# Hybrid GLA and sliding-window block: scratch layout, value and output buffering, and activation prefetch

A Trainium2 kernel in raw Bass for eight cores, reviewed for correctness before it was run.

## The reference

~~~python
import math
import jax, jax.numpy as jnp
from jax import lax
import numpy as np
D_MODEL = 2048
BATCH = 4
SEQ = 4096
DEPTH = 1
D_MIX = D_MODEL
D_GLA = D_MIX // 2
D_SWA = D_MIX - D_GLA
GLA_HEADS = 4
GLA_DK = D_GLA // 2 // GLA_HEADS
GLA_DV = D_GLA // GLA_HEADS
GLA_KW = GLA_HEADS * GLA_DK
GATE_RANK = 16
GATE_TAU = 16.0
GLA_CHUNK = 64
SWA_HEAD_DIM = 64
SWA_Q_HEADS = D_SWA // SWA_HEAD_DIM
SWA_KV_HEADS = 2
SWA_GROUP = SWA_Q_HEADS // SWA_KV_HEADS
SWA_KVW = SWA_KV_HEADS * SWA_HEAD_DIM
WINDOW = 128
D_FF = 4 * D_MODEL
SPLITS = (GLA_KW, GLA_KW, D_GLA, D_GLA, GATE_RANK, D_SWA, SWA_KVW, SWA_KVW)
D_IN = sum(SPLITS)
ALPHA = (2 * DEPTH) ** 0.25
BETA = (8 * DEPTH) ** -0.25
LN_EPS = 1e-5
RMS_EPS = 1e-5
kernel_name = "hybrid_gla_swa_sink_deepnorm"
def split_points():
    pts, acc = [], 0
    for s in SPLITS[:-1]:
        acc += s
        pts.append(acc)
    return pts
def layer_norm(x, g, b):
    xf = x.astype(jnp.float32)
    mu = jnp.mean(xf, axis=-1, keepdims=True)
    var = jnp.mean(jnp.square(xf - mu), axis=-1, keepdims=True)
    y = (xf - mu) * lax.rsqrt(var + LN_EPS) * g.astype(jnp.float32) + b.astype(jnp.float32)
    return y.astype(x.dtype)
def gla_mixer(q, k, v, gk, g_out, norm_w):
    B, S, H, dk = q.shape
    dv = v.shape[-1]
    C = GLA_CHUNK
    nc = S // C
    def to_chunks(t):
        return t.astype(jnp.float32).reshape(B, nc, C, H, t.shape[-1]).transpose(1, 0, 3, 2, 4)
    qc = to_chunks(q) * (dk ** -0.5)
    kc, vc, gc = to_chunks(k), to_chunks(v), to_chunks(gk)
    bc = jnp.cumsum(gc, axis=3)
    causal = jnp.tril(jnp.ones((C, C), dtype=bool))
    def step(state, inp):
        qb, kb, vb, bb = inp
        o_inter = jnp.einsum('bhcd,bhde->bhce', qb * jnp.exp(bb), state)
        diff = bb[:, :, :, None, :] - bb[:, :, None, :, :]
        decay = jnp.exp(jnp.where(causal[:, :, None], diff, -jnp.inf))
        attn = jnp.einsum('bhijd,bhjd->bhij', qb[:, :, :, None, :] * decay, kb)
        o_intra = jnp.einsum('bhij,bhje->bhie', attn, vb)
        b_last = bb[:, :, -1:, :]
        k_dec = kb * jnp.exp(b_last - bb)
        new_state = state * jnp.exp(b_last[:, :, 0, :, None]) + jnp.einsum('bhcd,bhce->bhde', k_dec, vb)
        return new_state, o_inter + o_intra
    state0 = jnp.zeros((B, H, dk, dv), jnp.float32)
    _, oc = lax.scan(step, state0, (qc, kc, vc, bc))
    o = oc.transpose(1, 0, 3, 2, 4).reshape(B, S, H, dv)
    o = o * lax.rsqrt(jnp.mean(jnp.square(o), axis=-1, keepdims=True) + RMS_EPS)
    o = o * norm_w.astype(jnp.float32) * jax.nn.silu(g_out.astype(jnp.float32))
    return o.reshape(B, S, H * dv).astype(q.dtype)
def swa_mixer(q, k, v, sinks):
    B, S, _, dh = q.shape
    W = WINDOW
    nb = S // W
    qb = q.astype(jnp.float32).reshape(B, nb, W, SWA_KV_HEADS, SWA_GROUP, dh)
    def band(t):
        tb = t.astype(jnp.float32).reshape(B, nb, W, SWA_KV_HEADS, dh)
        prev = jnp.concatenate([jnp.zeros_like(tb[:, :1]), tb[:, :-1]], axis=1)
        return jnp.concatenate([prev, tb], axis=2)
    kb, vb = band(k), band(v)
    s = jnp.einsum('bnqhgd,bnkhd->bnhgqk', qb, kb) * (dh ** -0.5)
    qi = jnp.arange(W)[:, None]
    kj = jnp.arange(2 * W)[None, :]
    in_window = (kj > qi) & (kj <= qi + W)
    blk = jnp.arange(nb)[:, None, None]
    valid = in_window[None] & ((blk > 0) | (kj[None] >= W))
    s = jnp.where(valid[None, :, None, None], s, -jnp.inf)
    sink = sinks.astype(jnp.float32).reshape(SWA_KV_HEADS, SWA_GROUP)[None, None, :, :, None, None]
    m = jnp.maximum(jnp.max(s, axis=-1, keepdims=True), sink)
    p = jnp.exp(s - m)
    denom = jnp.sum(p, axis=-1, keepdims=True) + jnp.exp(sink - m)
    o = jnp.einsum('bnhgqk,bnkhd->bnqhgd', p / denom, vb)
    return o.reshape(B, S, SWA_Q_HEADS * dh).astype(q.dtype)
def setup_inputs(seed: int = 0) -> dict:
    key = jax.random.key(seed)
    ks = jax.random.split(key, 12)
    f32 = jnp.float32
    x = jax.random.normal(ks[0], (BATCH, SEQ, D_MODEL), f32)
    col_scale = np.concatenate([np.full((s,), BETA if i in (2, 6, 7) else 1.0, np.float32)
                                for i, s in enumerate(SPLITS)])
    w_in = jax.random.normal(ks[1], (DEPTH, D_MODEL, D_IN), f32) * (D_MODEL ** -0.5) * jnp.asarray(col_scale)
    w_gk2 = jax.random.normal(ks[2], (DEPTH, GATE_RANK, GLA_KW), f32) * (GATE_RANK ** -0.5)
    b_gk = 0.1 * jax.random.normal(ks[3], (DEPTH, GLA_KW), f32)
    gla_norm_w = 1.0 + 0.02 * jax.random.normal(ks[4], (DEPTH, GLA_DV), f32)
    swa_sinks = 0.5 * jax.random.normal(ks[5], (DEPTH, SWA_Q_HEADS), f32)
    w_out = jax.random.normal(ks[6], (DEPTH, D_MIX, D_MODEL), f32) * (D_MIX ** -0.5) * BETA
    ln1_g = 1.0 + 0.02 * jax.random.normal(ks[7], (DEPTH, D_MODEL), f32)
    ln1_b = 0.02 * jax.random.normal(ks[8], (DEPTH, D_MODEL), f32)
    w_up = jax.random.normal(ks[9], (DEPTH, D_MODEL, D_FF), f32) * (D_MODEL ** -0.5)
    w_down = jax.random.normal(ks[10], (DEPTH, D_FF, D_MODEL), f32) * (D_FF ** -0.5) * BETA
    k2 = jax.random.split(ks[11], 2)
    ln2_g = 1.0 + 0.02 * jax.random.normal(k2[0], (DEPTH, D_MODEL), f32)
    ln2_b = 0.02 * jax.random.normal(k2[1], (DEPTH, D_MODEL), f32)
    return {"x": x, "w_in": w_in, "w_gk2": w_gk2, "b_gk": b_gk, "gla_norm_w": gla_norm_w,
            "swa_sinks": swa_sinks, "w_out": w_out, "ln1_g": ln1_g, "ln1_b": ln1_b,
            "w_up": w_up, "w_down": w_down, "ln2_g": ln2_g, "ln2_b": ln2_b}
def reference(x, w_in, w_gk2, b_gk, gla_norm_w, swa_sinks, w_out, ln1_g, ln1_b,
              w_up, w_down, ln2_g, ln2_b):
    B, S, _ = x.shape
    pts = split_points()
    for l in range(DEPTH):
        proj = jnp.einsum('bsd,de->bse', x, w_in[l])
        q_g, k_g, v_g, g_g, gk_lo, q_s, k_s, v_s = jnp.split(proj, pts, axis=-1)
        gk = jax.nn.log_sigmoid((jnp.einsum('bsr,rk->bsk', gk_lo, w_gk2[l]) + b_gk[l]).astype(jnp.float32)) / GATE_TAU
        gla_out = gla_mixer(q_g.reshape(B, S, GLA_HEADS, GLA_DK),
                            k_g.reshape(B, S, GLA_HEADS, GLA_DK),
                            v_g.reshape(B, S, GLA_HEADS, GLA_DV),
                            gk.reshape(B, S, GLA_HEADS, GLA_DK),
                            g_g.reshape(B, S, GLA_HEADS, GLA_DV),
                            gla_norm_w[l])
        swa_out = swa_mixer(q_s.reshape(B, S, SWA_Q_HEADS, SWA_HEAD_DIM),
                            k_s.reshape(B, S, SWA_KV_HEADS, SWA_HEAD_DIM),
                            v_s.reshape(B, S, SWA_KV_HEADS, SWA_HEAD_DIM),
                            swa_sinks[l])
        mix = jnp.einsum('bse,ed->bsd', jnp.concatenate([gla_out, swa_out], axis=-1), w_out[l])
        x = layer_norm(ALPHA * x + mix, ln1_g[l], ln1_b[l])
        hdn = jnp.square(jax.nn.relu(jnp.einsum('bsd,df->bsf', x, w_up[l])))
        ff = jnp.einsum('bsf,fd->bsd', hdn, w_down[l])
        x = layer_norm(ALPHA * x + ff, ln2_g[l], ln2_b[l])
    return x
~~~

## The kernel before

This version read memory that it had not written, or went out of bounds:

~~~text
RuntimeError: Attempt to read data for sbuf tensor xreg0 (id: 7) accessed memory that's uninitialized
~~~

~~~python
import contextlib
import numpy as np
import concourse.bass as bass
import concourse.mybir as mybir
from concourse.bass_utils import run_bass_kernel_spmd
F32 = mybir.dt.float32
BF16 = mybir.dt.bfloat16
AF = mybir.ActivationFunctionType
ALU = mybir.AluOpType
D = 2048
NTOK = 2048
NT = 1024
DFF = 8192
ALPHA = 2.0 ** 0.25
LN_EPS = 1e-5
RMS_EPS = 1e-5
WIN_COLS = 400 + 4 * 768 + 1024
RING = 16384
ENGS = ["pe", "act", "dve", "pool", "sp"]
class Tile:
    __slots__ = ("name", "w", "r")
    def __init__(self, name):
        self.name = name
        self.w = None
        self.r = {}
class Op:
    __slots__ = ("eng", "idx", "fn", "waits", "signal", "stream", "sval")
GRAIN = {"small": 4, "bnst": 96, "negcC": 32, "eC": 32}
class Prog:
    def __init__(self):
        self.ops = {e: [] for e in ENGS}
        self.waited = {e: {} for e in ENGS}
        self.streams = {}
        self.tiles = {}
        self.cache = {}
    def t(self, *key):
        tl = self.tiles.get(key)
        if tl is None:
            tl = Tile(key)
            self.tiles[key] = tl
        return tl
    def pieces(self, ap):
        if isinstance(ap, Tile):
            return [ap]
        name = ap.tensor.name
        if name.startswith("ps"):
            return [self.t(name)]
        dims = tuple((int(s), int(n)) for s, n in ap.ap)
        esz = mybir.dt.size(ap.dtype)
        key = (name, int(ap.offset), dims, esz)
        got = self.cache.get(key)
        if got is not None:
            return got
        grain = GRAIN.get(name, 512)
        off = int(ap.offset) % dims[0][0]
        free = [(s, n) for s, n in dims[1:] if n > 1 and s != 0]
        inner = (1, 1)
        if free:
            inner = free[-1]
            free = free[:-1]
        starts = [off]
        for s, n in free:
            starts = [b + s * i for b in starts for i in range(n)]
        span = (inner[1] - 1) * inner[0] + 1
        ids = set()
        for b in starts:
            ids.update(range(b * esz // grain, ((b + span) * esz - 1) // grain + 1))
        got = [self.t(name, i) for i in sorted(ids)]
        self.cache[key] = got
        return got
    def add(self, eng, fn, reads=(), writes=(), stream=None):
        op = Op()
        op.eng = eng
        op.fn = fn
        op.idx = len(self.ops[eng])
        op.signal = False
        op.stream = stream
        op.sval = None
        rt = [tl for ap in reads for tl in self.pieces(ap)]
        wt = [tl for ap in writes for tl in self.pieces(ap)]
        if stream is not None:
            self.streams[stream] = self.streams.get(stream, 0) + 1
            op.sval = 16 * self.streams[stream]
            wt.append(self.t("stream", stream))
        deps = []
        for tl in rt:
            if tl.w is not None:
                deps.append(tl.w)
        for tl in wt:
            if tl.w is not None:
                deps.append(tl.w)
            deps.extend(tl.r.values())
        best = {}
        for d in deps:
            if d.stream is not None:
                key = ("s", d.stream)
                val = d.sval
            else:
                if d.eng == eng and eng == "pe":
                    continue
                key = ("e", d.eng)
                val = d.idx
            if key not in best or val > best[key][0]:
                best[key] = (val, d)
        waits = []
        wd = self.waited[eng]
        for key, (val, d) in best.items():
            if val <= wd.get(key, -1):
                continue
            wd[key] = val
            waits.append(d)
            if d.stream is None:
                d.signal = True
        op.waits = waits
        rkey = ("s", stream) if stream is not None else ("e", eng)
        for tl in rt:
            tl.r[rkey] = op
        for tl in wt:
            tl.w = op
            tl.r = {}
        self.ops[eng].append(op)
        return op
    def emit(self, block, sems_eng, sems_stream):
        for e in ENGS:
            cnt = 0
            for op in self.ops[e]:
                if op.stream is None and op.signal:
                    cnt += 1
                    op.sval = cnt
        def run(h, e):
            for op in self.ops[e]:
                for d in op.waits:
                    sem = sems_stream[d.stream] if d.stream is not None else sems_eng[d.eng]
                    h.wait_ge(sem, d.sval)
                ins = op.fn(h)
                if op.stream is not None:
                    ins.then_inc(sems_stream[op.stream], 16)
                elif op.signal:
                    ins.then_inc(sems_eng[e], 1)
        block.tensor(lambda h: run(h, "pe"))
        block.scalar(lambda h: run(h, "act"))
        block.vector(lambda h: run(h, "dve"))
        block.gpsimd(lambda h: run(h, "pool"))
        block.sync(lambda h: run(h, "sp"))
def chain(*gens):
    for g in gens:
        yield from g
def advance(g):
    try:
        next(g)
        return True
    except StopIteration:
        return False
def drive(main, *lights):
    debt = [0.0 for _ in lights]
    while advance(main):
        for i, (g, rate) in enumerate(lights):
            debt[i] += rate
            while debt[i] >= 1.0:
                debt[i] -= 1.0
                if not advance(g):
                    debt[i] = -1e9
def build_program():
    nc = bass.Bass("TRN2", target_bir_lowering=False)
    def din(name, shape):
        return nc.dram_tensor(name, shape, F32, kind="ExternalInput").ap()
    x_own = din("x_own", [NTOK, D])
    xT_own = din("xT_own", [D, NTOK])
    xT_prev = din("xT_prev", [D, NTOK])
    w_in = din("w_in", [D, WIN_COLS])
    w_gk2 = din("w_gk2", [16, 512])
    b_gk = din("b_gk", [128, 4])
    normw = din("normw", [1, 256])
    sinks = din("sinks", [128, 8])
    w_out = din("w_out", [D, D])
    lnrow = din("lnrow", [4, D])
    w_up = din("w_up", [D, DFF])
    w_down = din("w_down", [DFF, D])
    masks = din("masks", [128, 4 * 128])
    scanpat = din("scanpat", [128, 512])
    ident_in = din("ident", [128, 128])
    y = nc.dram_tensor("y", [NTOK, D], F32, kind="ExternalOutput").ap()
    w_in_v = w_in.rearrange("(kc p) n -> p kc n", p=128)
    w_out_v = w_out.rearrange("(kc p) n -> p kc n", p=128)
    w_up_v = w_up.rearrange("(kc p) n -> p kc n", p=128)
    w_down_v = w_down.rearrange("(fc p) n -> p fc n", p=128)
    xT_own_v = xT_own.rearrange("(kc p) t -> p kc t", p=128)
    xT_prev_v = xT_prev.rearrange("(kc p) t -> p kc t", p=128)
    es = contextlib.ExitStack()
    with es:
        def sb(name, shape, dtype):
            return es.enter_context(nc.sbuf_tensor(name, shape, dtype))
        WR = sb("wring", [128, RING], BF16)
        XR = [sb(f"xreg{i}", [128, 16384], BF16) for i in range(2)]
        RA = sb("racc", [128, 32768], BF16)
        EX = sb("rext", [128, 8192], BF16)
        EY = sb("rexu", [128, 4096], BF16)
        ident_b = sb("ident_b", [128, 128], BF16)
        ones_b = sb("ones_b", [128, 64], BF16)
        masks_b = sb("masks_b", [128, 4, 128], BF16)
        pat_f = sb("pat_f", [128, 512], F32)
        wgk2_b = sb("wgk2_b", [16, 512], BF16)
        negb = sb("negb", [128, 4], F32)
        normw_bc = sb("normw_bc", [128, 256], F32)
        sinkexp = sb("sinkexp", [128, 8], F32)
        ksT = sb("ksT", [128, 2, 1152], BF16)
        vs = sb("vs", [128, 9, 128], BF16)
        tmpr_t = sb("tmpr", [128, 2, 512], F32)
        S_f = sb("S_f", [128, 4, 256], F32)
        S_b = sb("S_b", [128, 4, 256], BF16)
        negcC = sb("negcC", [128, 4, 8], F32)
        eC = sb("eC", [128, 4, 8], F32)
        small = sb("small", [128, 64], F32)
        bnst = sb("bnst", [128, 8, 4, 6], F32)
        ps = [es.enter_context(nc.psum_tensor(f"ps{i}", [128, 512], F32)) for i in range(8)]
        sems_eng = {e: es.enter_context(nc.semaphore(f"sem_{e}")) for e in ENGS}
        sems_stream = {}
        def f32v(reg, off, n):
            return reg[:, off:off + 2 * n].bitcast(F32)
        c_f = f32v(RA, 0, 4096).rearrange("p (h t) -> p h t", h=4)
        tmpf = [f32v(RA, 8192 + i * 1024, 512) for i in range(4)]
        ktT = [RA[:, 12288 + i * 1024: 12288 + (i + 1) * 1024] for i in range(2)]
        qtT = [RA[:, 14336 + i * 1024: 14336 + (i + 1) * 1024] for i in range(2)]
        kd_tok = [RA[:, 16384 + i * 1024: 16384 + (i + 1) * 1024].rearrange("p (t d) -> p t d", d=128) for i in range(2)]
        v_tok = RA[:, 18432:20480].rearrange("p (t e) -> p t e", e=256)
        gw = f32v(RA, 20480, 2048).rearrange("p (t e) -> p t e", e=256)
        qsT = [RA[:, 24576 + i * 4096: 24576 + (i + 1) * 4096].rearrange("p (c t) -> p c t", c=4) for i in range(2)]
        PT = [EX[:, i * 512:(i + 1) * 512] for i in range(8)]
        swtmp = [f32v(EX, 4096 + i * 1024, 512) for i in range(2)]
        kdT = [EX[:, 6144 + i * 512: 6144 + (i + 1) * 512] for i in range(2)]
        At4 = [EX[:, 7168 + i * 512: 7168 + (i + 1) * 512] for i in range(2)]
        gla_h = [EY[:, i * 2048:(i + 1) * 2048].rearrange("p (t e) -> p t e", e=256) for i in range(2)]
        gkloT = EY[0:16, 0:1024]
        junk = tmpr_t[:, 0, 0:128].bitcast(BF16)
        tmpr = [tmpr_t[:, i, :] for i in range(2)]
        x1b = [EY[:, i * 2048:(i + 1) * 2048] for i in range(2)]
        gbc = f32v(EX, 0, 2048)
        bbc = f32v(EX, 4096, 2048)
        XV = [XR[i][:, :].rearrange("p (k t) -> p k t", k=16) for i in range(2)]
        acc = [f32v(RA, t * 4096, 2048) for t in range(8)]
        def record(P, wplan):
            T = P.t
            wlog = []
            bank_ctr = [0]
            def next_bank():
                i = bank_ctr[0] % 8
                bank_ctr[0] += 1
                return ps[i]
            small_ctr = [0]
            def next_small(n=1):
                if n > 1 and small_ctr[0] % n:
                    small_ctr[0] += n - small_ctr[0] % n
                i = small_ctr[0] % 64
                small_ctr[0] += n
                return small[:, i:i + n]
            def mm(out, lhsT, rhs, start, stop):
                P.add("pe", lambda h: h.matmul(out, lhsT=lhsT, rhs=rhs, start=start, stop=stop), [lhsT, rhs], [out])
            def tr(out, in_):
                P.add("pe", lambda h: h.transpose(out, in_, ident_b[:]), [in_, ident_b[:]], [out])
            def act(out, in_, func, bias=None, scale=None, accum_out=None):
                kw = {}
                rd = [in_]
                wr = [out]
                if bias is not None:
                    kw["bias"] = bias
                    if not isinstance(bias, float):
                        rd.append(bias)
                if scale is not None:
                    kw["scale"] = scale
                    if not isinstance(scale, float):
                        rd.append(scale)
                if accum_out is not None:
                    kw["accum_out"] = accum_out
                    wr.append(accum_out)
                P.add("act", lambda h: h.activation(out, in_, func, **kw), rd, wr)
            def tt(out, in0, in1, op):
                P.add("dve", lambda h: h.tensor_tensor(out, in0, in1, op), [in0, in1], [out])
            def ts(out, in0, s1, s2, op0, op1):
                rd = [in0] + [s for s in (s1, s2) if s is not None and not isinstance(s, float)]
                P.add("dve", lambda h: h.tensor_scalar(out, in0, s1, s2, op0, op1), rd, [out])
            def stt(out, in0, scalar, in1, op0, op1):
                rd = [in0, in1] + ([] if isinstance(scalar, float) else [scalar])
                P.add("dve", lambda h: h.scalar_tensor_tensor(out, in0, scalar, in1, op0, op1), rd, [out])
            def cp(eng, out, in_):
                if eng == "act":
                    P.add("act", lambda h: h.copy(out, in_), [in_], [out])
                else:
                    P.add(eng, lambda h: h.tensor_copy(out, in_), [in_], [out])
            def memset(out, v):
                P.add("dve", lambda h: h.memset(out, v), [], [out])
            def dma(q, stream, out, in_, reads, writes):
                P.add(q, lambda h: h.dma_start(out=out, in_=in_), reads, writes, stream=stream)
            walloc = []
            wrel = set()
            wissued = [0]
            def alloc_w(j):
                while len(walloc) <= j:
                    _, nk, ncols = wplan[len(walloc)]
                    n = nk * ncols
                    lo = walloc[-1][1] if walloc else 0
                    if n == RING // 2:
                        lo = -(-lo // n) * n
                    if lo + n > RING:
                        lo = 0
                    walloc.append((lo, lo + n))
                return walloc[j]
            def w_view(lo, nk, ncols):
                return WR[:, lo:lo + nk * ncols].rearrange("p (k n) -> p k n", n=ncols)
            def issue_w():
                while wissued[0] < len(wplan):
                    j = wissued[0]
                    lo, hi = alloc_w(j)
                    if any(i not in wrel and walloc[i][0] < hi and lo < walloc[i][1] for i in range(max(0, j - 8), j)):
                        break
                    src_ap, nk, ncols = wplan[j]
                    out = w_view(lo, nk, ncols)
                    dma("pool", f"w{j % 6}", out, src_ap, [], [out])
                    wissued[0] += 1
            def load_w(src_ap, nk, ncols):
                i = len(wlog)
                wlog.append((src_ap, nk, ncols))
                if wplan is None:
                    return i, w_view(0, nk, ncols)
                issue_w()
                assert wissued[0] > i
                return i, w_view(alloc_w(i)[0], nk, ncols)
            def release_w(i):
                if wplan is not None:
                    wrel.add(i)
                    issue_w()
            xq = []
            def queue_xT(src_v, pi, reg):
                for half in range(2):
                    for kg in range(4):
                        c0 = pi * NT + half * 512
                        out = XV[reg][:, kg * 4:(kg + 1) * 4, half * 512:(half + 1) * 512]
                        xq.append((f"x{half * 4 + kg}", out, src_v[:, kg * 4:(kg + 1) * 4, c0:c0 + 512]))
            def issue_x(n):
                for _ in range(min(n, len(xq))):
                    s, out, in_ = xq.pop(0)
                    dma("pool", s, out, in_, [], [out])
            queue_xT(xT_prev_v, 0, 0)
            issue_x(4)
            dma("pool", "c0", wgk2_b[:], w_gk2, [], [wgk2_b[:]])
            dma("pool", "c1", ident_b[:], ident_in, [], [ident_b[:]])
            dma("sp", "c2", negb[:], b_gk, [], [negb[:]])
            dma("sp", "c3", pat_f[:], scanpat, [], [pat_f[:]])
            dma("sp", "c4", normw_bc[:], normw.partition_broadcast(128), [], [normw_bc[:]])
            dma("sp", "c5", sinkexp[:], sinks, [], [sinkexp[:]])
            memset(S_f[:], 0.0)
            memset(S_b[:], 0.0)
            memset(ones_b[:], 1.0)
            memset(ksT[:], 0.0)
            memset(vs[:], 0.0)
            ts(negb[:], negb[:], -1.0, None, ALU.mult, ALU.bypass)
            def do_pass(p):
                full = p >= 2
                pi = p % 2
                first_own = p == 2
                tok0 = pi * NT
                xT = XV[p % 2]
                mixT = XV[(p + 1) % 2]
                def proj_fm(wv, c0, m, half, bk):
                    for kc in range(16):
                        mm(bk[0:m, :], wv[:, kc, c0:c0 + m], xT[:, kc, half * 512:(half + 1) * 512], kc == 0, kc == 15)
                def proj_tm(wv, c0, n, t, out_ap):
                    for kc in range(16):
                        mm(out_ap, xT[:, kc, t * 128:(t + 1) * 128], wv[:, kc, c0:c0 + n], kc == 0, kc == 15)
                def misc():
                    wi, wv = load_w(w_in_v[:, :, 0:400], 16, 400)
                    for half in range(2):
                        bk = next_bank()
                        proj_fm(wv, 384, 16, half, bk)
                        cp("act", gkloT[:, half * 512:(half + 1) * 512], bk[0:16, :])
                        yield
                        if full:
                            for g in range(2):
                                bk = next_bank()
                                proj_fm(wv, g * 128, 128, half, bk)
                                cp("act", ksT[:, g, 128 + half * 512: 128 + (half + 1) * 512], bk[:, :])
                                yield
                        elif pi == 1 and half == 1:
                            for g in range(2):
                                bk = next_bank()
                                for kc in range(16):
                                    mm(bk[:, 0:128], wv[:, kc, g * 128:(g + 1) * 128], xT[:, kc, 896:1024], kc == 0, kc == 15)
                                cp("act", ksT[:, g, 1024:1152], bk[:, 0:128])
                            bk = next_bank()
                            proj_tm(wv, 256, 128, 7, bk[:, 0:128])
                            cp("act", vs[:, 8, :], bk[:, 0:128])
                            yield
                        for h in range(4):
                            bk = next_bank()
                            mm(bk[:, :], wgk2_b[:, h * 128:(h + 1) * 128], gkloT[:, half * 512:(half + 1) * 512], True, True)
                            tf = tmpf[(h * 2 + half) % 4]
                            act(tf, bk[:, :], AF.Exp, bias=negb[:, h:h + 1], scale=-1.0)
                            act(tf, tf, AF.Ln, bias=1.0)
                            P.add("dve", lambda hh, o=c_f[:, h, half * 512:(half + 1) * 512], d0=pat_f[:, :], d1=tf:
                                  hh.tensor_tensor_scan(o, d0, d1, 0.0, ALU.mult, ALU.add), [pat_f[:, :], tf],
                                  [c_f[:, h, half * 512:(half + 1) * 512]])
                        if full:
                            yield
                            bk = next_bank()
                            for j in range(4):
                                proj_tm(wv, 256, 128, half * 4 + j, bk[:, j * 128:(j + 1) * 128])
                            cp("act", vs[:, 1 + half * 4: 5 + half * 4, :], bk[:, :].rearrange("p (t e) -> p t e", t=4))
                        yield
                    release_w(wi)
                    ts(negcC[:].rearrange("p h c -> p (h c)"),
                       c_f.rearrange("p h (c t) -> p (h c) t", t=128)[:, :, 127], -1.0 / 16.0, None, ALU.mult, ALU.bypass)
                    act(eC[:].rearrange("p h c -> p (h c)"), negcC[:].rearrange("p h c -> p (h c)"), AF.Exp)
                def gla_proj(h):
                    hb = h % 2
                    base = 400 + h * 768
                    def kd_transposes(half):
                        bkb = next_bank()[:, :].bitcast(BF16)
                        for j in range(4):
                            tr(bkb[:, j * 128:(j + 1) * 128], kdT[half][:, j * 128:(j + 1) * 128])
                        cp("act", kd_tok[hb][:, half * 4:(half + 1) * 4, :], bkb[:, 0:512].rearrange("p (t d) -> p t d", t=4))
                    wi, wv = load_w(w_in_v[:, :, base:base + 384], 16, 384)
                    def k_step(half):
                        bk = next_bank()
                        proj_fm(wv, 0, 128, half, bk)
                        if full:
                            tf = tmpf[half]
                            act(tf, c_f[:, h, half * 512:(half + 1) * 512], AF.Exp, scale=1.0 / 16.0)
                            tt(ktT[hb][:, half * 512:(half + 1) * 512], bk[:, :], tf, ALU.mult)
                        tf = tmpf[2 + half]
                        for j in range(4):
                            cj = half * 4 + j
                            act(tf[:, j * 128:(j + 1) * 128], c_f[:, h, cj * 128:(cj + 1) * 128], AF.Exp,
                                bias=negcC[:, h, cj:cj + 1], scale=1.0 / 16.0)
                        tt(kdT[half], bk[:, :], tf, ALU.mult)
                    def v_step(tq):
                        bk = next_bank()
                        for j in range(2):
                            proj_tm(wv, 128, 256, tq * 2 + j, bk[:, j * 256:(j + 1) * 256])
                        cp("dve" if tq % 2 else "act", v_tok[:, tq * 2:tq * 2 + 2, :], bk[:, :].rearrange("p (t e) -> p t e", t=2))
                    k_step(0)
                    yield
                    k_step(1)
                    kd_transposes(0)
                    yield
                    for tq in range(4):
                        v_step(tq)
                        if tq == 0:
                            kd_transposes(1)
                        yield
                    release_w(wi)
                    if not full:
                        return
                    wi2, wv2 = load_w(w_in_v[:, :, base + 384:base + 768], 16, 384)
                    for half in range(2):
                        bk = next_bank()
                        proj_fm(wv2, 0, 128, half, bk)
                        tf = tmpf[half]
                        act(tf, c_f[:, h, half * 512:(half + 1) * 512], AF.Exp, scale=-1.0 / 16.0)
                        stt(qtT[hb][:, half * 512:(half + 1) * 512], bk[:, :], 128.0 ** -0.5, tf, ALU.mult, ALU.mult)
                        yield
                    for tq in range(4):
                        bk = next_bank()
                        for j in range(2):
                            proj_tm(wv2, 128, 256, tq * 2 + j, bk[:, j * 256:(j + 1) * 256])
                        tf = tmpf[2 + tq % 2]
                        act(tf, bk[:, :], AF.Silu)
                        tt(gw[:, tq * 2:tq * 2 + 2, :], tf.rearrange("p (t e) -> p t e", t=2),
                           normw_bc[:].unsqueeze(1).to_broadcast([128, 2, 256]), ALU.mult)
                        if tq == 3:
                            release_w(wi2)
                        yield
                def gla_chunks(h):
                    hb = h % 2
                    def chunk(t):
                        half = t // 4
                        if full:
                            bo = next_bank()
                            mm(bo[:, 0:256], At4[half][:, (t % 4) * 128:(t % 4 + 1) * 128], v_tok[:, t, :], True, False)
                            mm(bo[:, 0:256], qtT[hb][:, t * 128:(t + 1) * 128], S_b[:, h, :], False, True)
                        bu = next_bank()
                        mm(bu[:, 0:256], kd_tok[hb][:, t, :], v_tok[:, t, :], True, True)
                        stt(S_f[:, h, :], S_f[:, h, :], eC[:, h, t:t + 1], bu[:, 0:256], ALU.mult, ALU.add)
                        if full:
                            ss = next_small()
                            act(junk, bo[:, 0:256], AF.Square, accum_out=ss)
                            cp("act", S_b[:, h, :], S_f[:, h, :])
                            ln_ = next_small()
                            act(ln_, ss, AF.Ln, bias=RMS_EPS, scale=1.0 / 256.0)
                            rs = next_small()
                            act(rs, ln_, AF.Exp, scale=-0.5)
                            stt(gla_h[hb][:, t, :], bo[:, 0:256], rs, gw[:, t, :], ALU.mult, ALU.mult)
                        elif t == 7 and pi == 1:
                            cp("act", S_b[:, h, :], S_f[:, h, :])
                    def tpose(t):
                        bkb = next_bank()[:, :].bitcast(BF16)
                        for ec in range(2):
                            tr(bkb[:, ec * 128:(ec + 1) * 128], gla_h[hb][:, t, ec * 128:(ec + 1) * 128])
                        cp("act" if t % 2 else "dve", mixT[:, 2 * h:2 * h + 2, t * 128:(t + 1) * 128],
                           bkb[:, 0:256].rearrange("p (e t) -> p e t", e=2))
                    if full:
                        for half in range(2):
                            bk = next_bank()
                            for j in range(4):
                                t = half * 4 + j
                                mm(bk[:, j * 128:(j + 1) * 128], ktT[hb][:, t * 128:(t + 1) * 128],
                                   qtT[hb][:, t * 128:(t + 1) * 128], True, True)
                            tt(At4[half].rearrange("p (c t) -> p c t", c=4), bk[:, :].rearrange("p (c t) -> p c t", c=4),
                               masks_b[:, 0, :].unsqueeze(1).to_broadcast([128, 4, 128]), ALU.mult)
                        yield
                    for t in range(8):
                        if full and t:
                            tpose(t - 1)
                        chunk(t)
                        yield
                    if full:
                        tpose(7)
                        yield
                def swa_proj(g):
                    base = 400 + 4 * 768 + g * 512
                    wi, wv = load_w(w_in_v[:, :, base:base + 512], 16, 512)
                    for half in range(2):
                        for c in range(4):
                            bk = next_bank()
                            proj_fm(wv, c * 128, 128, half, bk)
                            cp("dve" if c % 2 else "act", qsT[g][:, c, half * 512:(half + 1) * 512], bk[:, :])
                            if half == 1 and c == 3:
                                release_w(wi)
                            yield
                def swa_blocks(g):
                    def st1(b):
                        for pq in range(2):
                            for kb in range(2):
                                bk = next_bank()
                                kcol = (b + kb) * 128
                                mm(bk[:, :], ksT[pq * 64:(pq + 1) * 64, g, kcol:kcol + 128],
                                   qsT[g][pq * 64:(pq + 1) * 64, :, b * 128:(b + 1) * 128], True, True)
                                mi = 1 if kb == 1 else (3 if (first_own and b == 0) else 2)
                                pt = PT[(b % 2) * 4 + pq * 2 + kb]
                                act(pt, bk[:, :], AF.Exp, scale=0.125)
                                ptv = pt.rearrange("p (c t) -> p c t", c=4)
                                tt(ptv, ptv, masks_b[:, mi, :].unsqueeze(1).to_broadcast([128, 4, 128]), ALU.mult)
                    def st2(b):
                        bn_ = next_bank()
                        bd_ = next_bank()
                        for pq in range(2):
                            for kb in range(2):
                                mm(bn_[pq * 64:(pq + 1) * 64, :], vs[:, b + kb, g * 64:(g + 1) * 64],
                                   PT[(b % 2) * 4 + pq * 2 + kb], kb == 0, kb == 1)
                        for pq in range(2):
                            for kb in range(2):
                                mm(bd_[pq * 64:(pq + 1) * 64, :], ones_b[:, :], PT[(b % 2) * 4 + pq * 2 + kb], kb == 0, kb == 1)
                        sw = swtmp[b % 2]
                        tt(sw.rearrange("p (c t) -> p c t", c=4), bd_[:, :].rearrange("p (c t) -> p c t", c=4),
                           sinkexp[:, g * 4:(g + 1) * 4].unsqueeze(2).to_broadcast([128, 4, 128]), ALU.add)
                        act(sw, sw, AF.Ln)
                        act(sw, sw, AF.Exp, scale=-1.0)
                        tt(mixT[:, 8 + 4 * g: 12 + 4 * g, b * 128:(b + 1) * 128],
                           bn_[:, :].rearrange("p (c t) -> p c t", c=4), sw.rearrange("p (c t) -> p c t", c=4), ALU.mult)
                    st1(0)
                    yield
                    for b in range(8):
                        if b + 1 < 8:
                            st1(b + 1)
                            yield
                        st2(b)
                        yield
                def carry():
                    for g in range(2):
                        cp("dve", ksT[:, g, 0:128], ksT[:, g, 1024:1152])
                    cp("dve", vs[:, 0, :], vs[:, 8, :])
                if not full:
                    drive(misc())
                    if p == 0:
                        dma("pool", "c6", masks_b[:].rearrange("p a b -> p (a b)"), masks, [], [masks_b[:]])
                    queue_xT(xT_prev_v if p == 0 else xT_own_v, 1 - pi, (p + 1) % 2)
                    last = None
                    for h in range(4):
                        issue_x(2)
                        if last is None:
                            drive(gla_proj(h))
                        else:
                            drive(gla_proj(h), (last, 1.5))
                            drive(last)
                        last = gla_chunks(h)
                    drive(last)
                    if pi == 1:
                        carry()
                    return
                if first_own:
                    act(sinkexp[:], sinkexp[:], AF.Exp)
                swa = chain(swa_blocks(0), swa_blocks(1))
                drive(misc())
                drive(swa_proj(0))
                drive(swa_proj(1), (swa, 1.0))
                drive(gla_proj(0), (swa, 1.0))
                g0, g1, g2, g3 = [gla_chunks(h) for h in range(4)]
                drive(gla_proj(1), (swa, 0.5), (g0, 1.0))
                drive(g0)
                drive(gla_proj(2), (swa, 0.5), (g1, 1.0))
                drive(g1)
                drive(swa)
                if pi == 0:
                    carry()
                proj3 = gla_proj(3)
                for _ in range(9):
                    advance(proj3)
                    advance(g2)
                drive(proj3, (g2, 1.0), (g3, 1.0))
                drive(g2)
                def load_res(t):
                    dma("sp", f"z{t}", acc[t], x_own[tok0 + t * 128: tok0 + (t + 1) * 128, :], [], [acc[t]])
                wo = [load_w(w_out_v[:, :, q * 512:(q + 1) * 512], 16, 512) for q in range(2)]
                wov = [wo[0][1], wo[1][1]]
                for q in (2, 3):
                    out = XR[p % 2][:, (q - 2) * 8192:(q - 1) * 8192].rearrange("p (k n) -> p k n", n=512)
                    dma("pool", f"wo{q}", out, w_out_v[:, :, q * 512:(q + 1) * 512], [], [out])
                    wov.append(out)
                for t in range(4):
                    load_res(t)
                def op_unit(q, t):
                    bk = next_bank()
                    for kc in range(16):
                        mm(bk[:, :], mixT[:, kc, t * 128:(t + 1) * 128], wov[q][:, kc, :], kc == 0, kc == 15)
                    zq = acc[t][:, q * 512:(q + 1) * 512]
                    stt(zq, zq, ALPHA, bk[:, :], ALU.mult, ALU.add)
                    P.add("dve", lambda hh, o=bnst[:, t, q, :], i=zq: hh.bn_stats(o, i), [zq], [bnst[:, t, q, :]])
                def normalise(t):
                    mv = next_small(2)
                    st = bnst[:, t].rearrange("p a b -> p (a b)")
                    P.add("dve", lambda hh, o=mv, i=st: hh.bn_aggr(o, i), [st], [mv])
                    ln_ = next_small()
                    act(ln_, mv[:, 1:2], AF.Ln, bias=LN_EPS)
                    rs = next_small()
                    act(rs, ln_, AF.Exp, scale=-0.5)
                    nm = next_small()
                    stt(nm, mv[:, 0:1], -1.0, rs, ALU.mult, ALU.mult)
                    act(acc[t], acc[t], AF.Identity, bias=nm, scale=rs)
                def affine(t):
                    tt(acc[t], acc[t], gbc, ALU.mult)
                    tt(acc[t], acc[t], bbc, ALU.add)
                def load_affine(i):
                    dma("sp", "gb0", gbc, lnrow[2 * i:2 * i + 1, :].partition_broadcast(128), [], [gbc])
                    dma("sp", "gb1", bbc, lnrow[2 * i + 1:2 * i + 2, :].partition_broadcast(128), [], [bbc])
                def to_x1T(t):
                    xb = x1b[t % 2]
                    for g8 in range(2):
                        bkb = next_bank()[:, :].bitcast(BF16)
                        for j in range(8):
                            dc = g8 * 8 + j
                            tr(bkb[:, j * 128:(j + 1) * 128], xb[:, dc * 128:(dc + 1) * 128])
                        cp("act" if g8 else "dve", mixT[:, g8 * 8:(g8 + 1) * 8, t * 128:(t + 1) * 128],
                           bkb.rearrange("p (k t) -> p k t", k=8))
                def ln1(t):
                    normalise(t)
                    yield
                    affine(t)
                    act(x1b[t % 2], acc[t], AF.Copy)
                    yield
                    yield
                    to_x1T(t)
                    yield
                def ln2(t):
                    normalise(t)
                    yield
                    affine(t)
                    dma("sp", f"y{t}", y[tok0 + t * 128: tok0 + (t + 1) * 128, :], acc[t], [acc[t]], [])
                    yield
                lns = []
                def step_lns():
                    for g in list(lns):
                        if not advance(g):
                            lns.remove(g)
                for q in range(4):
                    for t in range(4):
                        op_unit(q, t)
                        if q == 0:
                            advance(g3)
                        if q == 1 and t == 0:
                            drive(g3)
                            load_affine(0)
                            for t2 in range(4, 8):
                                load_res(t2)
                        step_lns()
                        if q == 3:
                            lns.append(ln1(t))
                for q in range(2):
                    for t in range(4, 8):
                        op_unit(q, t)
                        step_lns()
                    release_w(wo[q][0])
                for t in range(4, 8):
                    for q in (2, 3):
                        op_unit(q, t)
                        step_lns()
                    lns.append(ln1(t))
                hdn = XV[p % 2]
                def up_unit(wv, fcl, fc, half):
                    bk = next_bank()
                    for kc in range(16):
                        mm(bk[:, :], wv[:, kc, fcl * 128:(fcl + 1) * 128], mixT[:, kc, half * 512:(half + 1) * 512], kc == 0, kc == 15)
                    tf = tmpr[half]
                    act(tf, bk[:, :], AF.Relu)
                    tt(hdn[:, fc, half * 512:(half + 1) * 512], tf, tf, ALU.mult)
                def up_w(s, u):
                    c0 = s * 2048 + u * 512
                    return load_w(w_up_v[:, :, c0:c0 + 512], 16, 512)
                for s in range(4):
                    u0 = 0
                    if s == 0:
                        pair = [up_w(0, 0), up_w(0, 1)]
                        for half in range(2):
                            for u in range(2):
                                for fcl in range(4):
                                    if half == 1 and lns:
                                        while lns:
                                            step_lns()
                                    up_unit(pair[u][1], fcl, u * 4 + fcl, half)
                                    step_lns()
                                if half == 1:
                                    release_w(pair[u][0])
                        u0 = 2
                    for u in range(u0, 4):
                        wi, wv = up_w(s, u)
                        for fcl in range(4):
                            for half in range(2):
                                up_unit(wv, fcl, u * 4 + fcl, half)
                        release_w(wi)
                    if s == 0:
                        load_affine(1)
                    if s == 3 and pi == 0:
                        queue_xT(xT_own_v, 1, (p + 1) % 2)
                    for q in range(4):
                        wi, wv = load_w(w_down_v[:, s * 16:(s + 1) * 16, q * 512:(q + 1) * 512], 16, 512)
                        issue_x(2)
                        for t in range(8):
                            bk = next_bank()
                            for fc in range(16):
                                mm(bk[:, :], hdn[:, fc, t * 128:(t + 1) * 128], wv[:, fc, :], fc == 0, fc == 15)
                            zq = acc[t][:, q * 512:(q + 1) * 512]
                            if s == 0:
                                stt(zq, zq, ALPHA, bk[:, :], ALU.mult, ALU.add)
                            else:
                                tt(zq, zq, bk[:, :], ALU.add)
                            if s == 3:
                                P.add("dve", lambda hh, o=bnst[:, t, q, :], i=zq: hh.bn_stats(o, i), [zq], [bnst[:, t, q, :]])
                                if q == 3:
                                    step_lns()
                                    lns.append(ln2(t))
                        release_w(wi)
                while lns:
                    step_lns()
            for p in range(4):
                do_pass(p)
            P.add("sp", lambda h: h.nop(), [T("stream", f"y{t}") for t in range(8)], [])
            return wlog
        plan = record(Prog(), None)
        P = Prog()
        record(P, plan)
        for s in P.streams:
            sems_stream[s] = es.enter_context(nc.semaphore(f"sem_{s}"))
        block = es.enter_context(nc.Block())
        P.emit(block, sems_eng, sems_stream)
    return nc
def host_layout(x, w_in, w_gk2, b_gk, gla_norm_w, swa_sinks, w_out, ln1_g, ln1_b, w_up, w_down, ln2_g, ln2_b):
    f = np.float32
    w = np.asarray(w_in[0], f)
    qg, kg, vg, gg = w[:, 0:512], w[:, 512:1024], w[:, 1024:2048], w[:, 2048:3072]
    gk = w[:, 3072:3088]
    qs, ks, vsw = w[:, 3088:4112], w[:, 4112:4240], w[:, 4240:4368]
    cols = [ks[:, 0:64], ks[:, 0:64], ks[:, 64:128], ks[:, 64:128], vsw, gk]
    for h in range(4):
        cols += [kg[:, h * 128:(h + 1) * 128], vg[:, h * 256:(h + 1) * 256], qg[:, h * 128:(h + 1) * 128], gg[:, h * 256:(h + 1) * 256]]
    cols.append(qs)
    w_in_r = np.ascontiguousarray(np.concatenate(cols, axis=1))
    assert w_in_r.shape == (D, WIN_COLS)
    sinks = np.zeros((128, 8), f)
    sk = np.asarray(swa_sinks[0], f)
    for g in range(2):
        for c in range(4):
            for p in range(2):
                sinks[p * 64:(p + 1) * 64, g * 4 + c] = sk[8 * g + 2 * c + p]
    lnrow = np.stack([np.asarray(a[0], f) for a in (ln1_g, ln1_b, ln2_g, ln2_b)])
    j = np.arange(128)[:, None]
    i = np.arange(128)[None, :]
    causal = (j <= i).astype(f)
    cur = (j <= i).astype(f)
    prev = (j > i).astype(f)
    scanpat = np.ones((128, 512), f)
    scanpat[:, ::128] = 0.0
    common = {
        "w_in": w_in_r,
        "w_gk2": np.ascontiguousarray(np.asarray(w_gk2[0], f)),
        "b_gk": np.ascontiguousarray(np.asarray(b_gk[0], f).reshape(4, 128).T),
        "normw": np.ascontiguousarray(np.asarray(gla_norm_w[0], f)[None, :]),
        "sinks": sinks,
        "w_out": np.ascontiguousarray(np.asarray(w_out[0], f)),
        "lnrow": lnrow,
        "w_up": np.ascontiguousarray(np.asarray(w_up[0], f)),
        "w_down": np.ascontiguousarray(np.asarray(w_down[0], f)),
        "scanpat": scanpat,
        "ident": np.eye(128, dtype=f),
    }
    xs = np.asarray(x, f)
    in_maps = []
    for c in range(8):
        b, half = c // 2, c % 2
        m = dict(common)
        own = xs[b, half * NTOK:(half + 1) * NTOK]
        m["x_own"] = np.ascontiguousarray(own)
        m["xT_own"] = np.ascontiguousarray(own.T)
        m["xT_prev"] = np.ascontiguousarray(xs[b, 0:NTOK].T) if half == 1 else np.zeros((D, NTOK), f)
        prev0 = prev if half == 1 else np.zeros((128, 128), f)
        m["masks"] = np.ascontiguousarray(np.concatenate([causal, cur, prev, prev0], axis=1))
        in_maps.append(m)
    return in_maps
_NC_CACHE = {}
def kernel(x, w_in, w_gk2, b_gk, gla_norm_w, swa_sinks, w_out, ln1_g, ln1_b, w_up, w_down, ln2_g, ln2_b):
    in_maps = host_layout(x, w_in, w_gk2, b_gk, gla_norm_w, swa_sinks, w_out, ln1_g, ln1_b, w_up, w_down, ln2_g, ln2_b)
    if "nc" not in _NC_CACHE:
        _NC_CACHE["nc"] = build_program()
    res = run_bass_kernel_spmd(_NC_CACHE["nc"], in_maps, core_ids=list(range(8)))
    out = np.empty((4, 4096, D), np.float32)
    for c in range(8):
        b, half = c // 2, c % 2
        out[b, half * NTOK:(half + 1) * NTOK] = res.results[c]["y"]
    return out
~~~

## The change

The kernel runs four passes of 1024 tokens per core, two over the preceding half to build state and two over the core's own half. GLA chunk work and window attention are interleaved with the projection matmuls. This revision double-buffers the GLA value tile by head parity and turns the per-head output tile into a ring of four chunk tiles. It reorders the large scratch region so that the residual tiles loaded early lie over scratch that is already dead, and it issues all remaining activation loads at the start of each pass.

~~~diff
--- before.py
+++ after.py
@@ -218,19 +218,19 @@
         def f32v(reg, off, n):
             return reg[:, off:off + 2 * n].bitcast(F32)
         c_f = f32v(RA, 0, 4096).rearrange("p (h t) -> p h t", h=4)
         tmpf = [f32v(RA, 8192 + i * 1024, 512) for i in range(4)]
-        ktT = [RA[:, 12288 + i * 1024: 12288 + (i + 1) * 1024] for i in range(2)]
-        qtT = [RA[:, 14336 + i * 1024: 14336 + (i + 1) * 1024] for i in range(2)]
-        kd_tok = [RA[:, 16384 + i * 1024: 16384 + (i + 1) * 1024].rearrange("p (t d) -> p t d", d=128) for i in range(2)]
-        v_tok = RA[:, 18432:20480].rearrange("p (t e) -> p t e", e=256)
-        gw = f32v(RA, 20480, 2048).rearrange("p (t e) -> p t e", e=256)
-        qsT = [RA[:, 24576 + i * 4096: 24576 + (i + 1) * 4096].rearrange("p (c t) -> p c t", c=4) for i in range(2)]
+        qsT = [RA[:, 12288 + i * 4096: 12288 + (i + 1) * 4096].rearrange("p (c t) -> p c t", c=4) for i in range(2)]
+        ktT = [RA[:, 20480 + i * 1024: 20480 + (i + 1) * 1024] for i in range(2)]
+        qtT = [RA[:, 22528 + i * 1024: 22528 + (i + 1) * 1024] for i in range(2)]
+        kd_tok = [RA[:, 24576 + i * 1024: 24576 + (i + 1) * 1024].rearrange("p (t d) -> p t d", d=128) for i in range(2)]
+        v_tok = [r.rearrange("p (t e) -> p t e", e=256) for r in (RA[:, 26624:28672], EY[:, 2048:4096])]
+        gw = f32v(RA, 28672, 2048).rearrange("p (t e) -> p t e", e=256)
         PT = [EX[:, i * 512:(i + 1) * 512] for i in range(8)]
         swtmp = [f32v(EX, 4096 + i * 1024, 512) for i in range(2)]
         kdT = [EX[:, 6144 + i * 512: 6144 + (i + 1) * 512] for i in range(2)]
         At4 = [EX[:, 7168 + i * 512: 7168 + (i + 1) * 512] for i in range(2)]
-        gla_h = [EY[:, i * 2048:(i + 1) * 2048].rearrange("p (t e) -> p t e", e=256) for i in range(2)]
+        gla_h = [EY[:, 1024 + i * 256:1280 + i * 256] for i in range(4)]
         gkloT = EY[0:16, 0:1024]
         junk = tmpr_t[:, 0, 0:128].bitcast(BF16)
         tmpr = [tmpr_t[:, i, :] for i in range(2)]
         x1b = [EY[:, i * 2048:(i + 1) * 2048] for i in range(2)]
@@ -367,8 +367,9 @@
                     for kc in range(16):
                         mm(out_ap, xT[:, kc, t * 128:(t + 1) * 128], wv[:, kc, c0:c0 + n], kc == 0, kc == 15)
                 def misc():
                     wi, wv = load_w(w_in_v[:, :, 0:400], 16, 400)
+                    issue_x(8)
                     for half in range(2):
                         bk = next_bank()
                         proj_fm(wv, 384, 16, half, bk)
                         cp("act", gkloT[:, half * 512:(half + 1) * 512], bk[0:16, :])
@@ -434,9 +435,9 @@
                     def v_step(tq):
                         bk = next_bank()
                         for j in range(2):
                             proj_tm(wv, 128, 256, tq * 2 + j, bk[:, j * 256:(j + 1) * 256])
-                        cp("dve" if tq % 2 else "act", v_tok[:, tq * 2:tq * 2 + 2, :], bk[:, :].rearrange("p (t e) -> p t e", t=2))
+                        cp("dve" if tq % 2 else "act", v_tok[hb][:, tq * 2:tq * 2 + 2, :], bk[:, :].rearrange("p (t e) -> p t e", t=2))
                     k_step(0)
                     yield
                     k_step(1)
                     kd_transposes(0)
@@ -473,12 +474,12 @@
                     def chunk(t):
                         half = t // 4
                         if full:
                             bo = next_bank()
-                            mm(bo[:, 0:256], At4[half][:, (t % 4) * 128:(t % 4 + 1) * 128], v_tok[:, t, :], True, False)
+                            mm(bo[:, 0:256], At4[half][:, (t % 4) * 128:(t % 4 + 1) * 128], v_tok[hb][:, t, :], True, False)
                             mm(bo[:, 0:256], qtT[hb][:, t * 128:(t + 1) * 128], S_b[:, h, :], False, True)
                         bu = next_bank()
-                        mm(bu[:, 0:256], kd_tok[hb][:, t, :], v_tok[:, t, :], True, True)
+                        mm(bu[:, 0:256], kd_tok[hb][:, t, :], v_tok[hb][:, t, :], True, True)
                         stt(S_f[:, h, :], S_f[:, h, :], eC[:, h, t:t + 1], bu[:, 0:256], ALU.mult, ALU.add)
                         if full:
                             ss = next_small()
                             act(junk, bo[:, 0:256], AF.Square, accum_out=ss)
@@ -486,15 +487,15 @@
                             ln_ = next_small()
                             act(ln_, ss, AF.Ln, bias=RMS_EPS, scale=1.0 / 256.0)
                             rs = next_small()
                             act(rs, ln_, AF.Exp, scale=-0.5)
-                            stt(gla_h[hb][:, t, :], bo[:, 0:256], rs, gw[:, t, :], ALU.mult, ALU.mult)
+                            stt(gla_h[t % 4], bo[:, 0:256], rs, gw[:, t, :], ALU.mult, ALU.mult)
                         elif t == 7 and pi == 1:
                             cp("act", S_b[:, h, :], S_f[:, h, :])
                     def tpose(t):
                         bkb = next_bank()[:, :].bitcast(BF16)
                         for ec in range(2):
-                            tr(bkb[:, ec * 128:(ec + 1) * 128], gla_h[hb][:, t, ec * 128:(ec + 1) * 128])
+                            tr(bkb[:, ec * 128:(ec + 1) * 128], gla_h[t % 4][:, ec * 128:(ec + 1) * 128])
                         cp("act" if t % 2 else "dve", mixT[:, 2 * h:2 * h + 2, t * 128:(t + 1) * 128],
                            bkb[:, 0:256].rearrange("p (e t) -> p e t", e=2))
                     if full:
                         for half in range(2):
~~~

## The check

The check is the build for the chip, then a run in the instruction-level simulator with its race detector on. The run must end, and the outputs must be finite and agree with the reference within bounds. The ways it can end:

A. it passes
B. a data race: two accesses to the same memory (SBUF, PSUM or DRAM) that nothing orders, a PSUM bank conflict among them
C. a semaphore race: a wait that different increments can meet, or an increment or clear that is not ordered with a wait and can change what the wait sees
D. deadlock or hang: instructions wait on each other for ever, whether the build finds the cycle, the simulator stops, or the run times out
E. NaN or inf turns up in an output or on the way
F. wrong values: finite, but they differ from the reference by more than the check allows
G. a read of memory that was never written or still holds another tile's data, or an access out of bounds
H. the build refuses the kernel: no space, an operand or instruction that the hardware rules do not allow, or a check of the builder such as low-precision accumulation
I. the chip stops the program with an error

## The review, before the run

**The earlier failure.** `queue_xT` queues eight pieces and the preamble's `issue_x(4)` sends only half 0. Now `issue_x(8)` runs in `misc()` before any `proj_fm`, so half 1 of `xreg0` is written before it is read. Passes 1 and 2 receive all eight pieces from four `issue_x(2)` calls in the head loop. Pass 3 receives them from the four `issue_x(2)` calls at `s == 3`, after the last `up_unit` that reads that register. The new call finds an empty queue in those passes.

**Layout, in bf16 columns of `racc`.** `c_f` 0–8192, `tmpf` to 12288, `qsT` to 20480, `ktT` to 22528, `qtT` to 24576, `kd_tok` to 26624, `v_tok[0]` to 28672, `gw` to 32768. Nothing overlaps and the region ends exactly. In `rexu`, `gkloT` is 0–1024, `gla_h` is 1024–2048 and `v_tok[1]` is 2048–4096. `x1b` covers both halves of `rexu`, but it is first written during `q == 3`, when `g3` is finished.

**Residual loads over live scratch.** `load_res(0..3)` overwrites `c_f`, `tmpf` and `qsT[0]`. Projections and `swa` are complete by then, and `gla_chunks` reads none of these. `load_res(4..7)` and `load_affine(0)` follow `drive(g3)`, so `ktT`, `qtT`, `kd_tok`, `v_tok`, `gw` and `At4` are dead.

**Least trusted place: `proj3`, `g2`, `g3` and `op_unit`.** A full `gla_proj` yields 12 times: two k, four v, two q, four gate. A full `gla_chunks` yields 10 times: scores, eight chunks, last transpose.
- The nine paired steps bring `g2` through chunk 7. Gate step 9 writes `gw[0:2]`, which `g2` read at steps 2 and 3.
- In the following `drive`, `g2` does `tpose(7)` and then `g3` does its scores. `g3` next runs chunk 0, then `tpose(0)` and chunk 1.
- `op_unit(0,0)` needs `mixT[:, 6:8, 0:128]`, which `tpose(0)` has written. Each later `advance(g3)` supplies `tpose(t+1)` before `op_unit(0,t+1)`. `drive(g3)` completes tokens 4–7 before any unit reads them.

**Value tile.** `v_step` of head h+1 runs at steps 3–6 while head h's chunks are still reading. `v_tok[hb]` separates the two, and the heads that share a parity are separated by `drive(g0)` and `drive(g1)`. Passes 0 and 1 drain `last` before the next head begins. For `gla_h`, `tpose(t-1)` precedes `chunk(t)`, so four slots are ample.

**Ordering.** Every SBUF and PSUM operand goes through `pieces`. Reads wait on the last writer; writes wait on the last writer and all readers. ACT and DVE also wait on themselves. Each wait points to an earlier recorded operation, so no cycle can form. Successive DMAs of one stream are chained by the stream tile, so a multiple of 16 identifies one completion. Engine counts have one in-order incrementer.

**PSUM.** Tracking is by whole bank, rotating over eight. The tracker does not order two readers, but the ACT `Square` and the DVE `stt` on `bo` are chained through `ss`, `ln_` and `rs`. Groups that share a bank finish before the next `start`, which respects the zero-region rule on the Trainium skill's PSUM page.

**Weights.** The load and release order is unchanged, so the `wissued` assertion and ring reuse are as in the version that built. SBUF allocation is also unchanged.

**LayerNorm pipeline.** `step_lns` advances the oldest first, so `to_x1T(t)` reads `x1b[t%2]` before `ln1(t+2)` rewrites it. The list drains before half 1 of the first up projection and before `load_affine(1)`.

**Numerics.** A 128-token chunk gives c/16 of about 6 to 8, so the factored exponentials stay finite. State is fp32. Masks follow `exp` and scores are of unit scale.

**Residual doubt.** The previous run stopped in the first `misc`, so everything after it is unproven in the simulator. The tracker also relies on `bitcast` keeping name and offset consistent.

Chances: A 77%, B 5%, C 1%, D 1%, E 2%, F 7%, G 4%, H 2%, I 1%.

Forecast: A

## The result

The version passed the check. It also gave the right result on a Trainium2 chip.

## Why

**The read of `xreg0`.** The earlier run decides this one. `queue_xT` queues eight pieces and the preamble sends four with `issue_x(4)`, which are half 0. In the old code nothing more was issued until the head loop, after `drive(misc())`. So `proj_fm` for half 1 read token columns 512 to 1023 of each row chunk in `xreg0` before any write. The new `issue_x(8)` in `misc()` records the other four DMAs before those matmuls, and the tracker makes the matmuls wait for them. Later passes get all eight pieces from four `issue_x(2)` calls and find the queue empty in `misc()`.

**The value tile.** The tracker orders accesses as they are recorded, so a write recorded too early gives wrong values and no race. `drive` advances the projection first. In a full pass, `gla_proj(1)` records `v_step(0)` at step 3, writing chunks 0 and 1. `g0` reads chunk 1 only later in step 3, because its step 1 is scores and its step 2 is chunk 0. One shared tile would have fed it the next head's values.

The first two passes would have met the same trouble at the end. At rate 1.5, seven chunks are done after five steps. Step 6 then records `v_step(3)`, which writes chunk 7 before it is read. `v_tok[hb]` separates the two heads. The old tile's failure is not run.

**Residual loads over scratch.** `load_res(0..3)` writes `racc` columns 0 to 16384 while `g3` is still running. In the new order these columns hold `c_f`, `tmpf` and `qsT[0]`, all dead by then. In the old order columns 12288 to 16384 held `ktT` and `qtT`, and `qtT` is still read by `g3`'s chunks. The same damage would return if the first loop were `range(6)`, since `acc[5]` covers `ktT` and `qtT`. This too is not run.

**`g3` against the output projection.** After `drive(proj3, (g2, 1.0), (g3, 1.0))`, `g3` has taken three steps and `tpose(0)` is recorded. Each `advance(g3)` after `op_unit(0, t)` records `tpose(t+1)` before `op_unit(0, t+1)` reads those columns. With one `advance` fewer before `op_unit(0, 3)`, that unit would read old bytes. `drive(g3)` finishes before `load_affine(0)` overwrites `At4` and before `load_res(4..7)` overwrites the rest of `racc`.

**`gw`.** It is single. Step 9 of the next projection writes `gw[0:2]`, and by step 8 the running head has finished chunk 6. Each later write also trails its reads.

**`rexu`.** `gkloT`, `gla_h` and `v_tok[1]` are disjoint. `x1b` covers them, but it is first written by the `ln1` generators appended at `q == 3`, when `g3` is done. The ring of four has slack, since `tpose(t - 1)` is recorded before `chunk(t)`.

**Semaphores and PSUM.** Each wait names an operation recorded earlier, so the recorded order is a valid execution order. DMAs of one stream are chained through their stream tile. Banks are tracked whole, and the two readers of `bo` are chained through `ss`, `ln_` and `rs`. The simulator ran to the end with its race detector on.

**Not settled.** The edits were run only together, so the runs do not show which of them beyond `issue_x(8)` was necessary. The numerical margin is not shown.

## On a chip

The Trainium skill's "ScalarE: Activation LUTs" page gives measured error for the ScalarE table behind `Exp`. Accesses by two engines to one PSUM bank and quadrant, which the skill's "PSUM — Partial Sum Buffer" page says collide without arbitration when made at the same time, fall under outcome B of the check if nothing orders them, and in this code the whole-bank tracking and the chain on `bo` order them. Here a Trainium2 run gave the right result, so table error did no visible harm in that run.

## The review in hindsight

The forecast was right. Two steps decided it. The first counted the queued pieces: eight queued, four issued, and the rest sent by `issue_x(8)` before any half 1 read. The second counted yields for `proj3`, `g2`, `g3` and `op_unit`, which showed that each transpose is recorded before its reader.

One sentence is loose: "Passes 0 and 1 drain `last` before the next head begins." The line `drive(gla_proj(h), (last, 1.5))` runs the next head's projection while `last` is still reading. What is true is that `last` is drained before the next head of the same parity. `v_tok[hb]` is therefore needed in those passes too, for chunk 7. The conclusion does not change.

## What to carry to other kernels

Where a tracker derives waits from recording order, check the recording order itself: count the yields of each interleaved generator and see whether a shared buffer is rewritten before its last read. When a load is split into pieces, count pieces queued against pieces issued before the first read, as the failure on `xreg0` showed. When scratch is rearranged under a buffer that is loaded early, list what each overwritten range holds and name the last reader.
